# A change to a kernel

A Trainium2 kernel in Tile. Each change is traced through the code before it is run; then its result is given, and at the end why.

## The inputs

From the reference program:

~~~python
D_MODEL = 1024
BATCH = 1
SEQ = 1024
DEPTH = 1
CHUNK = 64
Q_BLOCK = 128
HEAD_DIM = 64
FOX_HEADS = 8
SB_HEADS = 8
FOX_WIDTH = FOX_HEADS * HEAD_DIM
SB_WIDTH = SB_HEADS * HEAD_DIM
MIX_WIDTH = FOX_WIDTH + SB_WIDTH
IN_SPLITS = (FOX_WIDTH, FOX_WIDTH, FOX_WIDTH, FOX_WIDTH, FOX_HEADS,
             SB_WIDTH, SB_WIDTH, SB_WIDTH, SB_WIDTH)
IN_WIDTH = 4 * FOX_WIDTH + FOX_HEADS + 4 * SB_WIDTH
DEEPNORM_ALPHA = (2.0 * DEPTH) ** 0.25
DEEPNORM_BETA = (8.0 * DEPTH) ** -0.25
LN_EPS = 1e-5
kernel_name = "hybrid_fox_stickbreaking_deepnorm_adaln"
_drawn_inputs = setup_inputs
def setup_inputs(seed: int = 0) -> dict:
    key = jax.random.key(seed)
    ks = jax.random.split(key, 16)
    x = jax.random.normal(ks[0], (BATCH, SEQ, D_MODEL), jnp.float32)
    c = jax.random.normal(ks[1], (BATCH, D_MODEL), jnp.float32)
    w_ada = jax.random.normal(ks[2], (DEPTH, D_MODEL, 3 * D_MODEL), jnp.float32) * (0.5 * D_MODEL ** -0.5)
    b_ada = 0.02 * jax.random.normal(ks[3], (DEPTH, 3 * D_MODEL), jnp.float32)
    col_scale = []
    for idx, w in enumerate(IN_SPLITS):
        is_value = idx in (2, 6)
        col_scale.append(jnp.full((w,), DEEPNORM_BETA if is_value else 1.0, jnp.float32))
    col_scale = jnp.concatenate(col_scale)
    w_in = jax.random.normal(ks[4], (DEPTH, D_MODEL, IN_WIDTH), jnp.float32) * (D_MODEL ** -0.5) * col_scale
    b_f = 2.0 + 0.5 * jax.random.normal(ks[5], (DEPTH, FOX_HEADS), jnp.float32)
    w_out = jax.random.normal(ks[6], (DEPTH, MIX_WIDTH, D_MODEL), jnp.float32) * (MIX_WIDTH ** -0.5) * DEEPNORM_BETA
    ln_g = 1.0 + 0.02 * jax.random.normal(ks[7], (DEPTH, D_MODEL), jnp.float32)
    ln_b = 0.02 * jax.random.normal(ks[8], (DEPTH, D_MODEL), jnp.float32)
    return {"x": x, "c": c, "w_ada": w_ada, "b_ada": b_ada, "w_in": w_in, "b_f": b_f,
            "w_out": w_out, "ln_g": ln_g, "ln_b": ln_b}
def setup_inputs(seed=0):
    import zlib
    import numpy as np
    out = dict(_drawn_inputs(seed))
    spreads = {}
    factors = {'b_ada': 8.0, 'b_f': 64.0, 'ln_g': 8.19, 'ln_b': 8.56}
    for name, (base, spread) in spreads.items():
        noise = np.random.default_rng([zlib.crc32(name.encode()), seed]).standard_normal(out[name].shape)
        drawn = base * np.exp(spread * noise) if base else spread * noise
        out[name] = __import__('jax').numpy.asarray(drawn.astype(out[name].dtype))
    for name, factor in factors.items():
        out[name] = (out[name] * factor).astype(out[name].dtype)
    return out
~~~

## The kernel

This version passes the check below. Parts that the changes do not touch are left out, as marked.

~~~python
from contextlib import ExitStack
import concourse.bass as bass
import concourse.tile as tile
from concourse import mybir
from concourse.masks import make_identity
from concourse._compat import with_exitstack
F32 = mybir.dt.float32
F32R = mybir.dt.float32r
AF = mybir.ActivationFunctionType
ALU = mybir.AluOpType
P = 128
SEQ = 1024
D = 1024
NB = 8
NPAIR = 8
HD = 64
EPS = 1e-5
ALPHA = 2.0 ** 0.25
SCALE = HD ** -0.5
MASKED = -1.0e30
BIG = 3.0e38
@with_exitstack
def tile_hybrid_layer(
# ... lines 24 to 34 left out
    b_f: bass.AP,
    w_out: bass.AP,
    ln_g: bass.AP,
    ln_b: bass.AP,
    out: bass.AP,
):
    nc = tc.nc
    cp = ctx.enter_context(tc.tile_pool(name="const", bufs=1))
    sb = ctx.enter_context(tc.tile_pool(name="sb", bufs=1))
    ps = ctx.enter_context(tc.tile_pool(name="ps", bufs=1, space=bass.MemoryType.PSUM))
    dr = ctx.enter_context(tc.tile_pool(name="dr", bufs=1, space=bass.MemoryType.DRAM))
    def big(tag, bufs, name, dt=F32, shape=None):
        return sb.tile(shape or [P, 1024], dt, tag=tag, bufs=bufs, name=name)
    def att_tile(name, dt=F32):
        return big("att", 6, name, dt)
    def pt_tile(which, name, dt=F32R, shape=None):
        return big("pth" if which == 0 else "ptl", 3, name, dt, shape)
    def acc_tile(name):
        return ps.tile([P, 512], F32, tag="acc", bufs=2, name=name)
    def pv_tile(name, other=False):
        return ps.tile([P, 512], F32, tag="fl" if other else "pv", bufs=1, name=name)
    def t_tile(name):
        return ps.tile([P, 512], F32, tag="T", bufs=2, name=name)
    def s_tile(name):
        return ps.tile([P, 2, 512], F32, tag="S", bufs=1, name=name)
    RING = 5
    WARM = (1, 1, 0, 0, 0)
    NORM_ON = {6: nc.vector, 7: nc.vector}
    FROW = 12
    SPACE = 3
    YSPACE = 2
    GATE = 3
    CASTS_FIRST = (2, 7)
    def after(*instructions):
        stack = ExitStack()
        for i in instructions:
            stack.enter_context(tc.issue_after(i.ins))
        return stack
    ident = cp.tile([P, P], F32, tag="ident", name="ident")
    make_identity(nc, ident)
    causal = cp.tile([P, P], F32, tag="causal", name="causal")
    nc.gpsimd.memset(causal, 0.0)
    nc.gpsimd.affine_select(out=causal, in_=causal, pattern=[[-1, P]], base=0,
                            channel_multiplier=1, compare_op=ALU.is_ge, fill=MASKED)
    ones = cp.tile([P, 1], F32, tag="ones", name="ones")
    nc.gpsimd.memset(ones, 1.0)
    half = cp.tile([P, 1], F32R, tag="half", name="half")
    nc.gpsimd.memset(half.bitcast(F32), 0.5)
    qz = [[cp.tile([P, P], F32R, tag=f"qz{h}{b}", name=f"qz{h}{b}") for b in range(2)] for h in range(2)]
    for h in range(2):
        for t in qz[h]:
            nc.gpsimd.memset(t.bitcast(F32), 0.0)
    gate = cp.tile([P, D], F32, tag="gate", name="gate")
    mhalf = cp.tile([P, 1], F32, tag="mhalf", name="mhalf")
    nc.gpsimd.memset(mhalf, -0.5)
    y_dr = dr.tile([NPAIR, P, SEQ], F32, tag="y_dr", name="y_dr")
    OPS = ("B11", "T3", "T2", "T4", "T1", "B21", "B22")
    wo_dr = dr.tile([len(OPS), 2, 2, P, D], F32, tag="wo_dr", name="wo_dr")
    YOPS = ("A11", "S3", "S2", "A22", "S1", "A12", "S4")
    yo_dr = dr.tile([len(YOPS), 2, P, 2, 2, 512], F32, tag="yo_dr", name="yo_dr")
    s_dr = dr.tile([4, P, 512], F32, tag="s_dr", name="s_dr")
    f_dr = dr.tile([8, SEQ], F32, tag="f_dr", name="f_dr")
    def raw_tile(name):
        return sb.tile([P, 528], F32, tag="wraw", bufs=3, name=name)
    def ring_w(key):
        return [sb.tile([P, 528], F32R, tag=tag, bufs=RING, name=f"{tag}_{key}") for tag in ("whi", "wlo")]
    def fetch_w(key, src, n, scale=None, home=None):
        raw = raw_tile(f"raw_{key}")[:, :n]
        nc.sync.dma_start(raw, src)
        if scale is not None:
            nc.gpsimd.tensor_tensor(raw, raw, scale, op=ALU.mult)
        hi, lo = home or ring_w(key)
        nc.gpsimd.tensor_scalar(hi[:, :n], raw, 1.0, 1.0, op0=ALU.mult, op1=ALU.mult)
        nc.gpsimd.tensor_tensor(lo[:, :n], raw, hi.bitcast(F32)[:, :n], op=ALU.subtract)
        return hi, lo
    def fetch_half(p, m, h):
        return fetch_w(f"{p}_{m}_{h}", w_qkg[p, m, h], 512)
    def fetch_m(p, m):
        return [fetch_half(p, m, h) for h in range(2)]
    E = mybir.EngineType
    start_order = tc.manual_schedule(engines={E.PE, E.SP})
    start_order.__enter__()
    c_sb = cp.tile([P, NB], F32, tag="c_sb", name="c_sb")
    nc.scalar.dma_start(c_sb, c_t)
    xt, wss_sb = [], []
    def load_x(t):
        xi = att_tile(f"x_{t}") if t < 6 else pt_tile(0, f"x_{t}", F32)
        nc.sync.dma_start(xi, x[t * P:(t + 1) * P, :])
        xt.append(xi)
    def load_ss(kb):
        t = sb.tile([P, 2, D], F32, tag="v", bufs=3, name=f"wss_{kb}")
        for a in ((0, 1), (1, 2)):
            nc.sync.dma_start(t[:, a[0]:a[1], :], w_ss[kb, :, a[0]:a[1], :])
        wss_sb.append(t)
    bss_sb = cp.tile([P, NB, 2], F32, tag="bss", name="bss_sb")
    sc = cp.tile([P, NB], F32, tag="sc", name="sc")
# ... lines 131 to 133 left out
    for kt in range(NB):
        nc.tensor.matmul(sc_all[:, kt // 4, kt % 4 * P:][:, :P], sc[:, kt:kt + 1].to_broadcast([P, P]), ident,
                         start=True, stop=True)
    powed, joined = [None], {}
    def ln_finish(st, name, with_eps=False):
        mv = sb.tile([P, 2], F32, tag="mv", bufs=3, name=f"mv_{name}")
        joined["last"] = nc.vector.bn_aggr(mv, st)
        rs = sb.tile([P, 2], F32, tag="rs", bufs=3, name=f"rs_{name}")
        var = mv[:, 1:2]
        if not with_eps:
            var = rs[:, 0:1]
            nc.gpsimd.tensor_scalar_add(var, mv[:, 1:2], EPS)
        powed[0] = nc.gpsimd.tensor_tensor(rs[:, 0:1], var, mhalf, op=ALU.pow)
        return mv, rs
    def ln_stats(src, name):
        st = sb.tile([P, 3, 6], F32, tag="st", bufs=3, name=f"st_{name}")[:, :2, :]
        nc.vector.bn_stats(st[:, 0, :], src[:, 0:512])
        nc.vector.bn_stats(st[:, 1, :], src[:, 512:1024])
        return ln_finish(st, name)
    u_hi = [big(f"u{kb}", 1, f"uh_{kb}", F32R) for kb in range(NB)]
    u_lo = [big(f"v{kb}", 1, f"ul_{kb}", F32R) for kb in range(NB)]
    modc = cp.tile([P, NB, 2], F32, tag="modc", name="modc")
    norm = {}
    def norm_stats(t):
        mv, rs = norm[t] = ln_stats(xt[t], f"a{t}")
        joined[t] = joined.pop("last")
        if t not in NORM_ON:
            nc.gpsimd.tensor_scalar(rs[:, 1:2], mv[:, 0:1], rs[:, 0:1], -1.0, op0=ALU.mult, op1=ALU.mult)
    def norm_x(t, a=0, b=D):
        mv, rs = norm[t]
        xs = xt[t][:, a:b]
        if t in NORM_ON:
            return NORM_ON[t].tensor_scalar(xs, xs, mv[:, 0:1], rs[:, 0:1], op0=ALU.subtract, op1=ALU.mult)
        return nc.scalar.activation(xs, xs, AF.Identity, scale=rs[:, 0:1], bias=rs[:, 1:2])
    def mod_term(kb, i):
        w = wss_sb[kb][:, i, :].rearrange("p (a b) -> p a b", a=2)
        return nc.vector.tensor_tensor_reduce(out=w, in0=sc_all, in1=w, op0=ALU.mult, op1=ALU.add, scale=1.0,
                                              scalar=bss_sb[:, kb, i:i + 1], accum_out=modc[:, kb, i:i + 1])
    xT = {}
    def u_turn(kb, a=0, b=512, tp=None, tiles=None):
        tp = xT[kb, a] = tp or t_tile(f"xT_{kb}_{a}")
        for t in tiles or range(a // P, b // P):
            nc.tensor.transpose(tp[:, t * P - a:t * P - a + P], xt[t][:, kb * P:(kb + 1) * P], ident)
    def u_high(kb, a=0, b=512):
        return nc.scalar.activation(u_hi[kb][:, a:b], xT[kb, a][:, :b - a], AF.Identity,
                                    scale=modc[:, kb, 0:1], bias=modc[:, kb, 1:2])
    def u_full(kb, a=0, b=512):
        full = xT[kb, a][:, :b - a]
        return nc.scalar.activation(full, full, AF.Identity, scale=modc[:, kb, 0:1], bias=modc[:, kb, 1:2])
    def u_round(kb, a=0, b=512):
        u_high(kb, a, b)
        return u_full(kb, a, b)
    def u_rest(kb, a=0, b=512):
        return nc.vector.tensor_tensor(u_lo[kb][:, a:b], xT.pop((kb, a))[:, :b - a],
                                       u_hi[kb].bitcast(F32)[:, a:b], op=ALU.subtract)
    def evac_q(p, ch, acc, qst, heads):
        s = slice(ch * 512, ch * 512 + 512)
        for h in heads:
            r = slice(h * HD, h * HD + HD)
            o = slice((1 - h) * HD, (1 - h) * HD + HD)
            nc.scalar.activation(qst[h][r, s], acc[r, :], AF.Copy, scale=SCALE)
            nc.vector.scalar_tensor_tensor(qst[h][o, s], acc[r, :], SCALE, qst[h].bitcast(F32)[r, s],
                                           op0=ALU.mult, op1=ALU.subtract)
# ... lines 197 to 211 left out
    def evac_g(p, ch, acc, sg):
        s = slice(ch * 512, ch * 512 + 512)
        nc.scalar.activation(sg[:, s], acc, AF.Tanh, scale=0.5)
        nc.vector.scalar_tensor_tensor(sg[:, s], sg[:, s], 1.0, acc, op0=ALU.add, op1=ALU.mult)
    def m_step(acc, tiles, kt, ch):
        hi, lo = tiles[kt // 4]
        c = slice((kt % 4) * P, (kt % 4) * P + P)
        s = slice(ch * 512, ch * 512 + 512)
        nc.tensor.matmul(acc, hi[:, c], u_hi[kt][:, s], start=(kt == 0), stop=False)
        nc.tensor.matmul(acc, hi[:, c], u_lo[kt][:, s], start=False, stop=False)
        nc.tensor.matmul(acc, lo[:, c], u_hi[kt][:, s], start=False, stop=(kt == NB - 1))
    qst, kst, klo, sgt, vt = {}, {}, {}, {}, {}
    def make_q(p):
        qst[p] = [big("q", 4, f"q_{p}_{h}", F32R) for h in range(2)]
    def make_k(p):
        kst[p] = [big("k", 4, f"k_{p}_{h}", F32R) for h in range(2)]
        klo[p] = big("kl", 2, f"kl_{p}", F32R)
    def make_g(p):
        sgt[p] = big("sg", 2, f"sg_{p}")
    def evac_m(p, m, ch, acc, heads=(0, 1)):
        if m == 0:
            evac_q(p, ch, acc, qst[p], heads)
        elif m == 1:
            return evac_k(p, ch, acc, kst[p], klo[p], heads)
        else:
            evac_g(p, ch, acc, sgt[p])
    def gen_m(p, m):
        tiles = fetch_m(p, m)
        yield
        (make_q, make_k, make_g)[m](p)
        for ch in ((1, 0) if m == 2 and p >= 4 else (0, 1)):
            acc = acc_tile(f"m_{p}_{m}_{ch}")
            for kt in range(NB):
                m_step(acc, tiles, kt, ch)
                if kt == NB - 1:
                    evac_m(p, m, ch, acc)
                if kt % 2 == 1:
                    yield
    fsb = cp.tile([P, 8, NB], F32, tag="fsb", name="fsb")
    flf = cp.tile([P, 1 + 8 * NB], F32, tag="flf", name="flf")
    nc.gpsimd.memset(flf[:, 0:1], 0.0)
    later = cp.tile([P, 8, NB], F32, tag="later", name="later")
    nc.gpsimd.memset(later, 1.0)
    nc.gpsimd.memset(later[:, :, 0:1], 0.0)
    def make_v(g):
        for p in (2 * g, 2 * g + 1):
            vt[p] = sb.tile([P, NB, 256], F32R, tag="v", bufs=3, name=f"v_{p}")
    v_last = []
    def v_tile(g, t, acc, quarters):
# ... lines 261 to 278 left out
        yield
    def gen_v(g, quarters=None, tiles=range(NB)):
        n = 264 if g == 1 else 256
        if quarters is None:
            quarters = []
            for h in range(4):
                src = w_vf[h] if g == 1 else w_v[g - (g > 1), h]
                quarters.append(fetch_w(f"v{g}_{h}", src, 2 * n))
        yield
        if g:
            make_v(g)
        for t in tiles:
            yield from v_tile(g, t, acc_tile(f"v_{g}_{t}"), quarters)
    def forget_logs():
        ff = fsb.rearrange("p h t -> p (h t)")
        ab = cp.tile([P, 64], F32, tag="fab", name="fab")
        lf = flf[:, 1:]
        nc.scalar.activation(ab, ff, AF.Abs)
        nc.scalar.activation(ab, ab, AF.Sigmoid)
        nc.scalar.activation(ab, ab, AF.Ln)
        nc.gpsimd.tensor_scalar(ff, ff, 0.0, 1.0, op0=ALU.min, op1=ALU.mult)
        nc.gpsimd.tensor_tensor(lf, ff, ab, op=ALU.add)
        return lf
    def forget_rows(lf):
# ... lines 303 to 313 left out
        fc = cp.tile([P, 64], F32, tag="fab", name="fc")
# ... lines 315 to 322 left out
    def load_fb(hh):
        fb[hh] = att_tile(f"fb_{hh}")
        nc.scalar.dma_start(fb[hh], f_dr[hh:hh + 1, :].to_broadcast([P, SEQ]))
# ... lines 326 to 329 left out
    def att_query(u):
        p, h, i = u
        zq[u] = z = qz[h][turn[h] % 2]
        turn[h] += 1
        r = slice(h * HD, h * HD + HD)
        nc.scalar.copy(z[r, :], qst[p][h].bitcast(F32)[r, i * P:i * P + P])
    def att_causal(u):
        p, h, i = u
        if p >= 4:
            f = fb[2 * (p - 4) + h]
            dg = slice(i * P, i * P + P)
            nc.vector.tensor_tensor(f[:, dg], f[:, dg], ps_causal[0][:, :P] if ps_causal else causal, op=ALU.add)
    def att_scores(u, following):
# ... lines 343 to 351 left out
        S = s_tile(f"S_{p}_{h}_{i}")
# ... lines 353 to 357 left out
        if p >= 4:
            a = att_tile(f"a_{p}_{h}_{i}")
            nl = sb.tile([P, 2], F32, tag="nl", bufs=4, name=f"nl_{p}_{h}_{i}")
# ... lines 361 to 407 left out
    def att_pv(p, h, j):
        acc = pv_tile(f"pv_{p}_{h}_{j}")
        last = 2 * j + 1
        def product(part, kb, m=P, start=False, stop=False):
            pt = st_pt[p, h, j, kb // 4][part]
            q0 = P if kb == last else 0
            nc.tensor.matmul(acc[:m, q0:256], vt[p][:, kb, h * P:h * P + m], pt[:, kb % 4, q0:],
                             start=start, stop=stop)
# ... lines 416 to 427 left out
        tm = yt = sb.tile([P, 256], F32, tag="ty", bufs=2, name=f"ty_{p}_{h}_{j}")
# ... lines 429 to 431 left out
        nc.sync.dma_start(y_dr[p, r, qs], yt[r, :])
    def chain(gens):
        for g in gens:
            yield from g
    def beside(main, side):
        for x_ in main:
            next(side, None)
            yield
        for _ in side:
            pass
    START = ((0, 0), (0, 1), (0, 2), (1, 0), (1, 1))
    NW = 4
    xt_early = t_tile("xT_early")
    acc0 = [t_tile("st_q0"), acc_tile("st_k0"), acc_tile("st_g0"), pv_tile("st_q1"), pv_tile("st_k1", True)]
    raw_w, split, split_at, used = {}, {}, {}, [0]
    raws = []
    def start_raw(n):
        if used[0] % 2 == 0:
            raws.append(big("qk"[len(raws) // 4], 4, f"raws_{len(raws)}"))
        a = used[0] % 2 * 512
        used[0] += n
        return raws[-1][:, a:a + n * 512]
    def load_w4(kb, n=1):
        raw = start_raw(n).rearrange("p (m c) -> p m c", m=NW)
        src = w_qkg.rearrange("p m h k c -> (p m) h k c")[0:NW, kb // 4, :, kb % 4 * P:(kb % 4 + n) * P]
        nc.sync.dma_start(raw, src.rearrange("m k c -> k m c"))
        for d in range(n):
            raw_w["k", kb + d] = raw[:, :, d * P:(d + 1) * P]
    def load_w1(h):
        raw = start_raw(1)
        nc.sync.dma_start(raw, w_qkg[START[NW][0], START[NW][1], h])
        raw_w["h", h] = raw.rearrange("p (m c) -> p m c", m=4)
    def start_split(key):
        n = len(split)
        if n < RING:
            hi, lo = ring_w(f"st{n}")
        else:
            home = (pt_tile(1, f"hw_{n}") if n < RING + 3 else pt_tile(0, f"hw_{n}") if n == RING + 3
                    else big("sg", 2, f"hw_{n}", F32R))
            hi, lo = home[:, :512], home[:, 512:]
        split[key] = hi, lo
        h3, l3 = (t[:, :512].rearrange("p (m c) -> p m c", m=4) for t in (hi, lo))
        first = nc.gpsimd.tensor_scalar(h3, raw_w[key], 1.0, 1.0, op0=ALU.mult, op1=ALU.mult) if key == ("k", 0) \
            else nc.scalar.copy(h3, raw_w[key])
        split_at[key] = (first,
                         nc.gpsimd.tensor_tensor(l3, raw_w[key], h3.bitcast(F32), op=ALU.subtract))
    def start_steps(ns, accs, kb, a=0, b=512, parts=(0, 1)):
        s = slice(a, b)
        w = {}
        for n in ns:
            hi, lo = split[("k", kb) if n < NW else ("h", kb // 4)]
            at = n if n < NW else kb % 4
            w[n] = hi[:, at * P:at * P + P], lo[:, at * P:at * P + P]
        if 0 in parts:
            turns = [(n, x) for n in ns for x in range(2)] if kb else [(n, x) for x in range(2) for n in ns]
# ... lines 487 to 491 left out
    def busy(n):
        for _ in range(n):
            nc.tensor.matmul(acc0[NW].rearrange("p (a b) -> p a b", a=4), ident,
                             ident.rearrange("p (a b) -> p a b", a=1).to_broadcast([P, 4, P]),
                             start=True, stop=True)
# ... lines 497 to 514 left out
    FIRST = 256
# ... lines 516 to 524 left out
    with after(mod_term(1, 0)):
        rest = u_rest(0)
    with after(rest):
        mod_term(1, 1)
    with after(rounded):
        norm_x(3, FIRST, D)
    start_split(("k", 1))
    load_ss(4)
    load_w4(4, 2)
    for p in range(2):
        make_q(p)
        make_k(p)
    ALL = range(NW + 1)
    v0_w, v0_raw = {}, {}
    spare = big("sg", 2, "v0_w2", F32R)
    v0_home = {2: (spare[:, :512], spare[:, 512:]),
               3: [sb.tile([P, 528], F32R, tag="wraw", bufs=3, name=f"v0_w3_{x}")[:, :512] for x in range(2)]}
    def v0_load(n):
        if n == 0:
            home = sb.tile([P, 4, 512], F32R, tag="v", bufs=3, name="v0_home")
            v0_home.update({m: (home[:, 2 * m], home[:, 2 * m + 1]) for m in range(2)})
        v0_raw[n] = start_raw(1)
        nc.sync.dma_start(v0_raw[n], w_v[0, n])
    def v0_split(n):
        hi, lo = v0_w[n] = v0_home[n]
        nc.scalar.copy(hi, v0_raw[n])
        nc.gpsimd.tensor_tensor(lo, v0_raw[n], hi.bitcast(F32), op=ALU.subtract)
    for kb in range(NB):
        last = kb == NB - 1
        if last:
            start_steps(ALL[:2], acc0, kb)
            for n in range(2):
# ... lines 557 to 570 left out
        with after(*sums):
            rest = u_rest(kb + 1)
        if kb + 2 < NB:
            with after(rest):
                mod_term(kb + 2, 1)
        if kb == 0:
# ... lines 577 to 605 left out
        if kb == 6:
            with after(rest):
                for t in (6, 7):
                    norm_stats(t)
            make_v(0)
    wg = {}
    def load_gate(kt):
        wg[kt] = att_tile(f"wg_{kt}")
        nc.sync.dma_start(wg[kt], w_gate[kt])
    def gate_term(kt, h):
        s = slice(h * 512, h * 512 + 512)
        if kt == 0:
            nc.gpsimd.tensor_scalar(gate[:, s], wg[kt][:, s], sc[:, 0:1], 1.0, op0=ALU.mult, op1=ALU.mult)
        else:
            nc.gpsimd.tensor_scalar(wg[kt][:, s], wg[kt][:, s], sc[:, kt:kt + 1], 1.0, op0=ALU.mult, op1=ALU.mult)
            nc.gpsimd.tensor_tensor(gate[:, s], gate[:, s], wg[kt][:, s], op=ALU.add)
    def gen_gate():
        parts = [pt_tile(0, f"gate_{x}") for x in range(2)]
        nc.scalar.copy(parts[0], gate)
        nc.gpsimd.tensor_tensor(parts[1], gate, parts[0].bitcast(F32), op=ALU.subtract)
        for _ in range(GATE):
            yield
        for h in range(2):
            s = slice(h * 512, h * 512 + 512)
            gp = t_tile(f"gate_{h}")
            for part in range(2):
                nc.tensor.matmul(gp, half.to_broadcast([P, P]), parts[part][:, s], start=(part == 0), stop=(part == 1))
            nc.vector.scalar_tensor_tensor(gate[:, s], bg[:, s], 0.5, gp, op0=ALU.mult, op1=ALU.add)
            yield
    def late_round(kb):
        u_turn(kb, 512, 1024)
        return u_round(kb, 512, 1024), u_rest(kb, 512, 1024)
    make_g(0)
    late_acc = s_tile("st_late")
    def v_first(t, acc):
        for _ in v_tile(0, t, acc, v0_w):
            pass
    v_first(0, late_acc[:, 0, :])
    with after(*v_last):
        for t in (5, 6, 7):
            norm_x(t)
    v_first(1, t_tile("v_0_1"))
    v_first(2, late_acc[:, 1, :])
    late_round(0)
    rounded = late_round(1)
    v_first(3, acc_tile("v_0_3"))
    acc1 = [late_acc[:, 0, :], late_acc[:, 1, :]]
    evacs = [(2, 0), (3, 0), (3, 1), (4, 0), (4, 1)]
    for kb in range(NB):
        if kb + 2 < NB:
            rounded = late_round(kb + 2)
        start_steps(range(2), acc1, kb, 512, 1024)
        if kb < 4:
            load_gate(kb)
            gate_term(kb, 0)
            gate_term(kb, 1)
        if kb == 3:
            v0_w.update((n, fetch_w(f"v0_{n}b", w_v[0, n], 512)) for n in (2, 3))
            for kt in range(4, NB):
                load_gate(kt)
                gate_term(kt, 0)
                gate_term(kt, 1)
            bg = pt_tile(1, "bg", F32)
            nc.sync.dma_start(bg, b_gate.to_broadcast([P, D]))
        if kb < len(evacs):
            n, h = evacs[kb]
# ... lines 672 to 674 left out
    for n in range(5):
# ... lines 676 to 679 left out
        if n == 2:
            floor.append(ps.tile([P, 512], F32, tag="fl", bufs=1, name="floor"))
            nc.vector.memset(floor[0][:, :512 - P], 0.0)
            nc.scalar.copy(floor[0][:, 512 - P:], ident)
    bf_sb = cp.tile([P, 8], F32, tag="bf", name="bf_sb")
    nc.sync.dma_start(bf_sb, b_f.to_broadcast([P, 8]))
    start_order.__exit__(None, None, None)
    pe_order = tc.manual_schedule(engines={E.PE})
    pe_order.__enter__()
    def gen_forget():
        logs = forget_logs()
        for _ in range(FROW):
            yield
        yield from forget_rows(logs)
    wop = {}
    def load_op(name, jp, tags):
        o = OPS.index(name)
        pair = []
        for x_ in range(2):
            tag = tags[x_]
            t = big(tag, {"q": 4, "k": 4, "pth": 3, "ptl": 3}.get(tag, 1), f"w{name}_{jp}_{x_}", F32R)
            nc.sync.dma_start(t.bitcast(F32), wo_dr[o, x_, jp])
            pair.append(t)
        wop[name, jp] = pair
    def w_of(name, j, a=0, b=512):
        at = j % 2 * 512
        return (t[:, at + a:at + b] for t in wop[name, j // 2])
    LOW, HIGH = slice(0, 512), slice(512, 1024)
    def take(key, src):
        raw = raw_tile(f"raw_{key}")[:, :512]
        nc.sync.dma_start(raw, src)
        return raw
    def less(out, a, b):
        nc.vector.tensor_tensor(out, a, b, op=ALU.subtract)
        return out
    def cast(hi, lo, raw, engine=None):
        nc.scalar.copy(hi, raw)
        (engine or nc.gpsimd).tensor_tensor(lo, raw, hi.bitcast(F32), op=ALU.subtract)
    def gen_split_out():
        def fetch(pr, h, key):
            s = slice(h * 512, h * 512 + 512)
            raw = take(f"o{key}", w_out[pr * P:(pr + 1) * P, s])
            nc.gpsimd.tensor_tensor(raw, raw, gate[:, s], op=ALU.mult)
            return raw
        def store(name, j, raw):
            hi, lo = (t[:, :512] for t in ring_w(f"o{name}{j}"))
            cast(hi, lo, raw)
            at = slice(j % 2 * 512, j % 2 * 512 + 512)
            for x_, t in enumerate((hi, lo)):
                nc.sync.dma_start(wo_dr[OPS.index(name), x_, j // 2, :, at], t.bitcast(F32))
        def pause(n=SPACE):
            for _ in range(n):
                yield
        for j in range(4):
            cur = fetch(j, 0, f"a{j}")
            store("B11", j, cur)
            yield from pause()
            new = fetch(j, 1, f"b{j}")
            cur = less(new, new, cur)
            store("T1", j, cur)
            yield from pause()
            new = fetch(4 + j, 1, f"c{j}")
            store("B22", j, new)
            cur = less(new, new, cur)
            yield from pause()
            store("T2", j, cur)
            yield from pause()
            new = fetch(j, 0, f"d{j}")
            store("T3", j, less(new, cur, new))
            yield from pause()
            new = fetch(4 + j, 0, f"e{j}")
            store("B21", j, new)
            new = less(new, new, cur)
            yield from pause()
            store("T4", j, new)
            yield from pause()
    def y_stage(name, j, raw, engine=None):
        hi, lo = (t[:, :512] for t in ring_w(f"y{name}{j}"))
        cast(hi, lo, raw, engine or nc.vector)
        for x_, t in enumerate((hi, lo)):
            nc.sync.dma_start(yo_dr[YOPS.index(name), j // 2, :, j % 2, x_], t.bitcast(F32))
    def gen_y_first():
        for j in range(4):
            a = take(f"A11{j}", y_dr[j, :, LOW])
            y_stage("A11", j, a)
            for _ in range(YSPACE):
                yield
            b = take(f"A21{j}", y_dr[j, :, HIGH])
            less(b, a, b)
            nc.sync.dma_start(s_dr[j], b)
            y_stage("S3", j, b)
            for _ in range(YSPACE):
                yield
    def until(steps):
        while done[0] < steps:
            yield
    def gen_y_pair(j, space):
        a = take(f"A22{j}", y_dr[4 + j, :, HIGH])
        y_stage("A22", j, a)
        yield
        b = take(f"A21{j}", y_dr[j, :, HIGH])
        nc.vector.tensor_tensor(b, a, b, op=ALU.add)
        y_stage("S1", j, b)
        for _ in range(space):
            yield
        b = take(f"S3{j}", s_dr[j])
        less(b, a, b)
        y_stage("S2", j, b)
        for _ in range(space):
            yield
        a = take(f"A12{j}", y_dr[4 + j, :, LOW])
        y_stage("A12", j, a)
        yield
        less(b, a, b)
        y_stage("S4", j, b)
        for _ in range(space):
            yield
    lgb = {}
    def load_ln():
        lgb[0] = [att_tile(f"ln_{x_}") for x_ in "gb"]
        nc.sync.dma_start(lgb[0][0], ln_g.to_broadcast([P, D]))
        nc.sync.dma_start(lgb[0][1], ln_b.to_broadcast([P, D]))
    ps_ln = []
    def ln_to_psum():
        both = s_tile("ps_gain")
        ps_ln.append([both[:, c, :] for c in range(2)])
        ps_ln.append([t_tile(f"ps_bias_{c}") for c in range(2)])
        for i in range(2):
            for c in range(2):
                nc.scalar.copy(ps_ln[i][c], lgb[0][i][:, c * 512:c * 512 + 512])
    yop = {}
    def y_big(name, jp):
        t = yop[name, jp] = sb.tile([P, 2, 2, 512], F32R, tag="v", bufs=3, name=f"y{name}_{jp}")
        nc.sync.dma_start(t.bitcast(F32), yo_dr[YOPS.index(name), jp])
        for d in range(2):
            yop[name, 2 * jp + d, "t"] = [t[:, d, x_, :] for x_ in range(2)]
    def y_two(name, jp, tags, parts=2):
        o = YOPS.index(name)
        pair = []
        for x_, tag in enumerate(tags):
            t = big(tag, 4 if tag in "qk" else 1, f"y{name}_{jp}_{x_}", F32R)
            t3 = t.rearrange("p (a b) -> p a b", a=2)
            nc.sync.dma_start(t3.bitcast(F32)[:, :parts], yo_dr[o, jp, :, :parts, x_])
            pair.append(t3)
        for d in range(2):
            yop[name, 2 * jp + d, "t"] = [t[:, d] for t in pair]
    def y_ring(name, j, load=True):
        pair = yop[name, j, "t"] = [t[:, :512] for t in ring_w(f"{name}_{j}")]
        if load:
            for x_, t in enumerate(pair):
                nc.sync.dma_start(t.bitcast(F32), yo_dr[YOPS.index(name), j // 2, :, j % 2, x_])
    held = []
    def last_pair_low():
        a = take("A22_3", y_dr[7, :, HIGH])
        y_stage("A22", 3, a, nc.gpsimd)
        b = take("A21_3", y_dr[3, :, HIGH])
        nc.gpsimd.tensor_tensor(b, a, b, op=ALU.add)
        y_stage("S1", 3, b, nc.gpsimd)
        b = take("S3_3", s_dr[3])
        less(b, a, b)
        y_ring("S2", 3, False)
        cast(*yop["S2", 3, "t"], b)
        held.append(b)
    def last_pair_high(c):
        s2 = held[0]
        if len(held) == 1:
            held.append(raw_tile("A12_3"))
            y_ring("S4", 3, False)
        a = held[1]
        nc.sync.dma_start(a[:, c], y_dr[7, :, c])
        cast(*(t[:, c] for t in yop["A12", 3, "t"]), a[:, c])
        nc.gpsimd.tensor_tensor(s2[:, c], a[:, c], s2[:, c], op=ALU.subtract)
        cast(*(t[:, c] for t in yop["S4", 3, "t"]), s2[:, c])
    def block_step(acc, yname, wname, t, j, a=0, b=512):
        yh, yl = (v[:, t * P:(t + 1) * P] for v in yop[yname, j, "t"])
        hi, lo = w_of(wname, j, a, b)
        acc = acc[:, :b - a]
        nc.tensor.matmul(acc, yh, hi, start=j == 0, stop=False)
        nc.tensor.matmul(acc, yl, hi, start=False, stop=False)
        nc.tensor.matmul(acc, yh, lo, start=False, stop=j == 3)
    lower, upper, c1, u2 = {}, {}, {}, []
    def load_rows(t):
        lower[t] = big("k" if t < 2 else "q", 4, f"r_{4 + t}")
        nc.sync.dma_start(lower[t], x[(4 + t) * P:(5 + t) * P, :])
    def load_upper(t):
        upper[t] = att_tile(f"r_{t}")
        nc.sync.dma_start(upper[t], x[t * P:(t + 1) * P, :])
    def add_to(r, s, acc):
        nc.vector.tensor_tensor(r[:, s], r[:, s], acc, op=ALU.add)
    stats = {}
    def row_stats(r, t, h, s, n=2):
        if h == 0:
            stats[t] = sb.tile([P, 3, 6], F32, tag="st", bufs=3, name=f"st_b{t}")[:, :n, :]
        nc.vector.bn_stats(stats[t][:, h, :], r[:, s])
    def lower_done(t):
        r, row = lower[t], 4 + t
        def small(name):
            return sb.tile([P, 2], F32, tag="rs", bufs=3, name=f"{name}_{row}")
        sums, rs, squares = small("sums"), small("rs"), [pv_tile(f"sq_{x_}_{row}", x_) for x_ in range(2)]
        mv = sb.tile([P, 2], F32, tag="mv", bufs=3, name=f"mv_{row}")
        nc.scalar.activation(r, r, AF.Identity, accum_out=sums[:, 0:1])
        nc.gpsimd.tensor_scalar(mv[:, 0:1], sums[:, 0:1], -1.0 / D, 1.0, op0=ALU.mult, op1=ALU.mult)
        for x_, s in enumerate((LOW, HIGH)):
            nc.scalar.activation(squares[x_], r[:, s], AF.Square, bias=mv[:, 0:1],
                                 accum_out=(sums[:, 1:2], mv[:, 1:2])[x_])
        nc.gpsimd.tensor_tensor(rs[:, 0:1], sums[:, 1:2], mv[:, 1:2], op=ALU.add)
        nc.gpsimd.tensor_scalar(rs[:, 0:1], rs[:, 0:1], 1.0 / D, EPS, op0=ALU.mult, op1=ALU.add)
        nc.gpsimd.tensor_tensor(rs[:, 0:1], rs[:, 0:1], mhalf, op=ALU.pow)
        nc.gpsimd.tensor_tensor(rs[:, 1:2], mv[:, 0:1], rs[:, 0:1], op=ALU.mult)
        nc.scalar.activation(r, r, AF.Identity, scale=rs[:, 0:1], bias=rs[:, 1:2])
    def lower_out(t):
        r, row = lower[t], 4 + t
        for s in (LOW, HIGH):
            nc.gpsimd.tensor_tensor(r[:, s], r[:, s], lgb[0][0][:, s], op=ALU.mult)
            nc.vector.tensor_tensor(r[:, s], r[:, s], lgb[0][1][:, s], op=ALU.add)
        nc.sync.dma_start(out[row * P:(row + 1) * P, :], r)
    def upper_start(t):
        for s, part in ((LOW, c1[t // 2][:, t % 2 * 512:][:, :512]), (HIGH, u2[t // 2][:, t % 2])):
            nc.vector.scalar_tensor_tensor(upper[t][:, s], upper[t][:, s], ALPHA, part,
                                           op0=ALU.mult, op1=ALU.add)
    def upper_done(t):
        r = upper[t]
        final = t == 0
        mv, rs = ln_finish(stats[t], f"b{t}", with_eps=final)
        for a, b in ((0, 512), (512, 832)) if final else ((0, 512), (512, 1024)):
# ... lines 905 to 907 left out
            nc.vector.scalar_tensor_tensor(r[:, a:b], r[:, a:b], rs[:, 0:1], bias,
                                           op0=ALU.mult, op1=ALU.add)
            nc.sync.dma_start(out[t * P:(t + 1) * P, a:b], r[:, a:b])
        if final:
            e = slice(832, 1024)
            nc.gpsimd.tensor_scalar(rs[:, 1:2], mv[:, 0:1], rs[:, 0:1], -1.0, op0=ALU.mult, op1=ALU.mult)
            nc.scalar.activation(r[:, e], r[:, e], AF.Identity, scale=rs[:, 0:1], bias=rs[:, 1:2])
            nc.gpsimd.tensor_tensor(r[:, e], r[:, e], lgb[0][0][:, e], op=ALU.mult)
            nc.vector.tensor_tensor(r[:, e], r[:, e], ps_ln[1][1][:, 832 - 512:], op=ALU.add)
            nc.sync.dma_start(out[t * P:(t + 1) * P, e], r[:, e])
    def gen_first_half():
        for p0 in (0, 2):
# ... lines 920 to 945 left out
    def product(acc, yname, wname, t):
        for j in range(4):
            block_step(acc, yname, wname, t, j)
            yield
    def gen_second_half():
        u2[:] = [pt_tile(x_, f"u2_{x_}", F32, [P, 2, 512]) for x_ in range(2)]
        for p0 in (0, 2):
            ts = (p0, p0 + 1)
            for t in ts:
                acc = acc_tile(f"p6_{t}")
                yield from product(acc, "S2", "T2", t)
                nc.vector.tensor_tensor(u2[t // 2][:, t % 2], c1[t // 2][:, t % 2 * 512:][:, :512], acc, op=ALU.add)
                for s in (LOW, HIGH):
                    add_to(lower[t], s, u2[t // 2][:, t % 2])
            if p0 == 2:
                for jp in range(2):
                    load_op("B22", jp, (("u6", "v6"), ("u7", "v7"))[jp])
                for j in range(3):
                    y_ring("S4", j)
            for t in ts:
                acc = acc_tile(f"p4_{t}")
                yield from product(acc, "A22", "T4", t)
                add_to(lower[t], LOW, acc)
            for t in ts:
                acc = acc_tile(f"p5_{t}")
                yield from product(acc, "S1", "T1", t)
                add_to(lower[t], HIGH, acc)
                add_to(u2[t // 2], t % 2, acc)
                lower_done(t)
# ... lines 975 to 979 left out
    def gen_last():
        for t in range(3, -1, -1):
            final = t == 0
            if not final:
                lower_out({3: 2, 2: 3}.get(t)) if t > 1 else None
            acc = acc_tile(f"p2_{t}")
            for j in range(4):
                block_step(acc, "A12", "B21", t, j)
                yield
            add_to(upper[t], LOW, acc)
            groups = ((0, 256), (256, 512)) if final else ((0, 512),)
            row_stats(upper[t], t, 0, LOW, 1 + len(groups))
            if final:
                nc.gpsimd.tensor_scalar_add(stats[t][:, 0, 2:3], stats[t][:, 0, 2:3], EPS * D)
            for g, (a, b) in enumerate(groups):
                acc = acc_tile(f"p3_{t}_{a}")
                for j in range(4):
                    block_step(acc, "S4", "B22", t, j, a=a, b=b)
                    yield
                s = slice(512 + a, 512 + b)
                add_to(upper[t], s, acc[:, :b - a])
                row_stats(upper[t], t, 1 + g, s)
            upper_done(t)
    def gen_last_g(p):
        tiles = fetch_m(p, 2)
        yield
        make_g(p)
        accs = [acc_tile(f"m_{p}_2_{ch}") for ch in range(2)]
        for kt in range(NB):
            for ch in (1, 0):
                m_step(accs[ch], tiles, kt, ch)
            if kt == NB - 1:
                for ch in (1, 0):
                    evac_m(p, 2, ch, accs[ch])
            name, jp = (("B11", 0), ("B11", 1), ("T3", 0), ("T3", 1), ("S3", 0), ("S3", 1), ("T2", 0), ("T2", 1))[kt]
            (y_two if name == "S3" else load_op)(name, jp, (f"u{kt}", f"v{kt}"))
            yield
    fillers = chain([
        beside(chain([gen_v(0, v0_w, range(4, NB)), gen_m(1, 2)]), gen_gate()),
        gen_m(2, 0), gen_m(2, 1), gen_v(1),
        beside(chain([gen_m(2, 2), gen_m(3, 0), gen_m(3, 1), gen_m(3, 2)]), gen_forget()),
        beside(chain([gen_m(4, 0), gen_m(4, 1), gen_v(2),
                      gen_m(4, 2), gen_m(5, 0), gen_m(5, 1), gen_m(5, 2),
                      gen_m(6, 0), gen_m(6, 1), gen_v(3), gen_m(6, 2),
                      gen_m(7, 0), gen_m(7, 1)]),
               chain([gen_split_out(), gen_y_first(), until(168), gen_y_pair(0, 2), until(203), gen_y_pair(1, 2)])),
        gen_last_g(7),
    ])
    FILL = (18, 36, 34, 34, 36, 36, 29, 8)
    LEAD = 2
    LAG = 2
    W0 = 100.0
    OUT0 = 4
    TAIL = (2, 2, 2, 2, 2, 2, 4, 4, 4, 4, 8)
    G7 = 6
    PREP = {0: lambda: y_big("A11", 0), 3: lambda: y_big("A11", 1), 11: last_pair_low,
            6: lambda: y_ring("S2", 0), 7: lambda: y_ring("S2", 1), 8: lambda: y_ring("S2", 2)}
    third = gen_y_pair(2, 1)
    done = [0]
    def fill(want):
        while done[0] < want:
            done[0] += 1
            next(fillers, None)
    def order(p):
        if p < 4:
            return [(p, h, i) for h in range(2) for i in range(NB)]
        if p < NPAIR - 1:
            return [(p, h, i) for h in range(2) for i in reversed(range(NB))]
        return [(p, h, i + d) for i in reversed(range(0, NB, 2)) for h in range(2) for d in (1, 0)]
    units = [u for p in range(NPAIR) for u in order(p)]
    want = [0.0]
    for p in range(NPAIR):
        size = [W0 + u[2] + 1 for u in order(p)]
# ... lines 1053 to 1060 left out
    LAST = 16 * (NPAIR - 1)
    tail = chain([gen_first_half(), gen_second_half(), gen_last()])
    for k in range(len(units) + LAG + 1):
        if k < len(units):
# ... lines 1065 to 1069 left out
            with after(*last_evac if k == 0 else ()):
                att_scores(units[k], units[k + 1] if k + 1 < len(units) else None)
            if k == 16 * 4 - 1:
                ps_causal.append(ps.tile([P, 512], F32, tag="fl", bufs=1, name="ps_causal"))
# ... lines 1074 to 1079 left out
        fill(want[2 * k + LEAD + 1])
        while ready:
            att_pv(*ready.pop(0))
        if LAG <= k < len(units) + LAG:
            u = units[k - LAG]
            att_transpose(u)
            seen.add(u)
            if (u[0], u[1], u[2] ^ 1) in seen:
                ready.append((u[0], u[1], u[2] // 2))
        fill(want[2 * k + LEAD + 2])
        if k >= LAST + OUT0:
            for _ in range(TAIL[min(k - LAST - OUT0, len(TAIL) - 1)]):
                next(tail, None)
        if 3 <= k - LAST < 7:
            load_rows(k - LAST - 3)
        if 2 <= k - LAST < 9:
            next(third, None)
        if k - LAST in PREP:
            PREP[k - LAST]()
    load_ln()
    for jp in range(2):
        load_op("B21", jp, ("pth", "ptl"))
        y_two("A12", jp, ("qk"[jp],) * 2, 2 - jp)
    for t in range(4):
        load_upper(t)
    last_pair_high(slice(256, 512))
    last_pair_high(slice(0, 256))
    for _ in tail:
        pass
    pe_order.__exit__(None, None, None)
_OUTS = [((1024, 1024), 'float32')]
def _layout(i):
    import numpy as np
    w_ada, b_ada, w_in, w_out = (np.asarray(i[k])[0] for k in ('w_ada', 'b_ada', 'w_in', 'w_out'))
    a = {}
    a['x'] = np.asarray(i['x'])[0]
    a['c_t'] = np.asarray(i['c']).reshape(8, 128).T
    a['b_ss'] = np.stack([b_ada[1024:2048].reshape(8, 128), b_ada[:1024].reshape(8, 128)], 2).transpose(1, 0, 2)
    a['b_gate'] = b_ada[None, 2048:]
    ss = np.stack([w_ada[:, 1024:2048], w_ada[:, :1024]], 0).reshape(2, 1024, 8, 128)
    a['w_ss'] = ss.transpose(2, 3, 0, 1)
    a['w_gate'] = w_ada[:, 2048:].reshape(8, 128, 1024)
    base = {'q': (2056, 0), 'k': (2568, 512), 'v': (3080, 1024), 'g': (3592, 1536)}
    def cols(n, p):
        o = base[n][p // 4] + (p % 4) * 128
        return w_in[:, o:o + 128]
    m = np.stack([np.stack([cols(n, p) for n in 'qkg'], 0) for p in range(8)], 0)
    a['w_qkg'] = m.reshape(8, 3, 2, 4, 128, 128).transpose(0, 1, 2, 4, 3, 5).reshape(8, 3, 2, 128, 512)
    def quarter(w):
        n = w.shape[1]
        return w.reshape(4, 2, 128, n).transpose(0, 2, 1, 3).reshape(4, 128, 2 * n)
# ... lines 1131 to 1133 left out
    a['b_f'] = np.asarray(i['b_f'])
    a['w_out'] = np.concatenate([w_out[512:], w_out[:512]], 0)
    a['ln_g'] = np.asarray(i['ln_g'])
    a['ln_b'] = np.asarray(i['ln_b'])
    return a
def kernel(**inputs):
    import numpy as _np
    import concourse.bacc as _bacc
    import concourse.tile as _tile
    from concourse import mybir as _mybir
    from concourse.bass_utils import run_bass_kernel_spmd as _run
    nc = _bacc.Bacc("TRN2", target_bir_lowering=False, num_devices=1, dynamic_dma_scratch_size=2048)
    arrays, args = {}, []
    for name, v in _layout(inputs).items():
        a = _np.ascontiguousarray(v)
        arrays[f"in_{name}_dram"] = a
        args.append(nc.dram_tensor(f"in_{name}_dram", a.shape, _mybir.dt.from_np(a.dtype), kind="ExternalInput").ap())
    for i, (shape, dtype) in enumerate(_OUTS):
        dt = _mybir.dt.from_np(_np.dtype(dtype))
        args.append(nc.dram_tensor(f"out_{i}_dram", shape, dt, kind="ExternalOutput").ap())
# ... lines 1154 to 1158 left out
~~~

## The check

Each version is built for the chip and then run in the instruction-level simulator with its race detector on. The run must end, and the outputs must be finite and agree with the reference within bounds. A version can fail by a data race, a semaphore race, a deadlock, NaN or inf, wrong values, a read of memory that it has not written, or a refusal by the build. The simulator fills memory that was never written with NaN and refuses most reads of bytes that still belong to an earlier tile. Tile gives a tile its slot at its first write; tiles of one tag take their slots in the order in which the code first writes them, while other ready work may be reordered; a deadlock over slots is found when the kernel is built.

## Change 1, to the kernel above

~~~diff
--- before.py
+++ after.py
@@ -61,8 +61,7 @@
     WARM = (1, 1, 0, 0, 0)
     NORM_ON = {6: nc.vector, 7: nc.vector}
     FROW = 12
-    SPACE = 3
-    YSPACE = 2
+    SPACE = (1, 2)
     GATE = 3
     CASTS_FIRST = (2, 7)
     def after(*instructions):
@@ -84,7 +83,6 @@
     for h in range(2):
         for t in qz[h]:
             nc.gpsimd.memset(t.bitcast(F32), 0.0)
-    gate = cp.tile([P, D], F32, tag="gate", name="gate")
     mhalf = cp.tile([P, 1], F32, tag="mhalf", name="mhalf")
     nc.gpsimd.memset(mhalf, -0.5)
     y_dr = dr.tile([NPAIR, P, SEQ], F32, tag="y_dr", name="y_dr")
@@ -537,8 +535,9 @@
     ALL = range(NW + 1)
     v0_w, v0_raw = {}, {}
     spare = big("sg", 2, "v0_w2", F32R)
+    home3 = big("gate", 1, "v0_w3", F32R)
     v0_home = {2: (spare[:, :512], spare[:, 512:]),
-               3: [sb.tile([P, 528], F32R, tag="wraw", bufs=3, name=f"v0_w3_{x}")[:, :512] for x in range(2)]}
+               3: [home3[:, x * 512:x * 512 + 512] for x in range(2)]}
     def v0_load(n):
         if n == 0:
             home = sb.tile([P, 4, 512], F32R, tag="v", bufs=3, name="v0_home")
@@ -649,6 +648,7 @@
     late_round(0)
     rounded = late_round(1)
     v_first(3, acc_tile("v_0_3"))
+    gate = big("gate", 1, "gate")
     acc1 = [late_acc[:, 0, :], late_acc[:, 1, :]]
     evacs = [(2, 0), (3, 0), (3, 1), (4, 0), (4, 1)]
     for kb in range(NB):
@@ -715,85 +715,114 @@
     def cast(hi, lo, raw, engine=None):
         nc.scalar.copy(hi, raw)
         (engine or nc.gpsimd).tensor_tensor(lo, raw, hi.bitcast(F32), op=ALU.subtract)
+    def pause(n):
+        for _ in range(n):
+            yield
+    def send(where, pair):
+        for x_, t in enumerate(pair):
+            nc.sync.dma_start(where[x_], t.bitcast(F32))
     def gen_split_out():
-        def fetch(pr, h, key):
-            s = slice(h * 512, h * 512 + 512)
-            raw = take(f"o{key}", w_out[pr * P:(pr + 1) * P, s])
-            nc.gpsimd.tensor_tensor(raw, raw, gate[:, s], op=ALU.mult)
-            return raw
-        def store(name, j, raw):
-            hi, lo = (t[:, :512] for t in ring_w(f"o{name}{j}"))
-            cast(hi, lo, raw)
+        rest = [None]
+        def scaled(raw, h):
+            nc.gpsimd.tensor_tensor(raw, raw, gate[:, HIGH if h else LOW], op=ALU.mult)
+        def load(pr, h, key):
+            return take(f"o{key}", w_out[pr * P:(pr + 1) * P, HIGH if h else LOW])
+        def split(name, j, raw):
+            pair = [t[:, :512] for t in ring_w(f"o{name}{j}")]
+            cast(*pair, raw)
             at = slice(j % 2 * 512, j % 2 * 512 + 512)
-            for x_, t in enumerate((hi, lo)):
-                nc.sync.dma_start(wo_dr[OPS.index(name), x_, j // 2, :, at], t.bitcast(F32))
-        def pause(n=SPACE):
-            for _ in range(n):
-                yield
+            rest[0] = ([wo_dr[OPS.index(name), x_, j // 2, :, at] for x_ in range(2)], pair)
+        def flush():
+            if rest[0]:
+                send(*rest[0])
+            rest[0] = None
         for j in range(4):
-            cur = fetch(j, 0, f"a{j}")
-            store("B11", j, cur)
-            yield from pause()
-            new = fetch(j, 1, f"b{j}")
+            cur = load(j, 0, f"a{j}")
+            yield from pause(SPACE[0])
+            scaled(cur, 0)
+            split("B11", j, cur)
+            yield from pause(SPACE[1])
+            flush()
+            new = load(j, 1, f"b{j}")
+            yield from pause(SPACE[0])
+            scaled(new, 1)
             cur = less(new, new, cur)
-            store("T1", j, cur)
-            yield from pause()
-            new = fetch(4 + j, 1, f"c{j}")
-            store("B22", j, new)
+            split("T1", j, cur)
+            yield from pause(SPACE[1])
+            flush()
+            new = load(4 + j, 1, f"c{j}")
+            yield from pause(SPACE[0])
+            scaled(new, 1)
+            split("B22", j, new)
             cur = less(new, new, cur)
-            yield from pause()
-            store("T2", j, cur)
-            yield from pause()
-            new = fetch(j, 0, f"d{j}")
-            store("T3", j, less(new, cur, new))
-            yield from pause()
-            new = fetch(4 + j, 0, f"e{j}")
-            store("B21", j, new)
+            yield from pause(SPACE[1])
+            flush()
+            split("T2", j, cur)
+            yield from pause(SPACE[1])
+            flush()
+            new = load(j, 0, f"d{j}")
+            yield from pause(SPACE[0])
+            scaled(new, 0)
+            split("T3", j, less(new, cur, new))
+            yield from pause(SPACE[1])
+            flush()
+            new = load(4 + j, 0, f"e{j}")
+            yield from pause(SPACE[0])
+            scaled(new, 0)
+            split("B21", j, new)
             new = less(new, new, cur)
-            yield from pause()
-            store("T4", j, new)
-            yield from pause()
-    def y_stage(name, j, raw, engine=None):
-        hi, lo = (t[:, :512] for t in ring_w(f"y{name}{j}"))
-        cast(hi, lo, raw, engine or nc.vector)
-        for x_, t in enumerate((hi, lo)):
-            nc.sync.dma_start(yo_dr[YOPS.index(name), j // 2, :, j % 2, x_], t.bitcast(F32))
+            yield from pause(SPACE[1])
+            flush()
+            split("T4", j, new)
+            yield from pause(SPACE[1])
+            flush()
+    def y_cast(name, j, raw, engine=None):
+        pair = [t[:, :512] for t in ring_w(f"y{name}{j}")]
+        cast(*pair, raw, engine or nc.vector)
+        return [yo_dr[YOPS.index(name), j // 2, :, j % 2, x_] for x_ in range(2)], pair
     def gen_y_first():
         for j in range(4):
             a = take(f"A11{j}", y_dr[j, :, LOW])
-            y_stage("A11", j, a)
-            for _ in range(YSPACE):
-                yield
             b = take(f"A21{j}", y_dr[j, :, HIGH])
+            yield
+            one = y_cast("A11", j, a)
             less(b, a, b)
+            yield
+            send(*one)
+            one = y_cast("S3", j, b)
+            yield
+            send(*one)
             nc.sync.dma_start(s_dr[j], b)
-            y_stage("S3", j, b)
-            for _ in range(YSPACE):
-                yield
+            yield
     def until(steps):
         while done[0] < steps:
             yield
-    def gen_y_pair(j, space):
+    def gen_y_pair(j, engine=None):
         a = take(f"A22{j}", y_dr[4 + j, :, HIGH])
-        y_stage("A22", j, a)
-        yield
         b = take(f"A21{j}", y_dr[j, :, HIGH])
-        nc.vector.tensor_tensor(b, a, b, op=ALU.add)
-        y_stage("S1", j, b)
-        for _ in range(space):
-            yield
+        yield
+        one = y_cast("A22", j, a, engine)
+        (engine or nc.vector).tensor_tensor(b, a, b, op=ALU.add)
+        yield
+        send(*one)
+        one = y_cast("S1", j, b, engine)
+        yield
+        send(*one)
         b = take(f"S3{j}", s_dr[j])
+        yield
         less(b, a, b)
-        y_stage("S2", j, b)
-        for _ in range(space):
-            yield
+        one = y_cast("S2", j, b, engine)
+        yield
+        send(*one)
         a = take(f"A12{j}", y_dr[4 + j, :, LOW])
-        y_stage("A12", j, a)
-        yield
+        yield
+        one = y_cast("A12", j, a, engine)
         less(b, a, b)
-        y_stage("S4", j, b)
-        for _ in range(space):
-            yield
+        yield
+        send(*one)
+        one = y_cast("S4", j, b, engine)
+        yield
+        send(*one)
     lgb = {}
     def load_ln():
         lgb[0] = [att_tile(f"ln_{x_}") for x_ in "gb"]
@@ -831,10 +860,12 @@
     held = []
     def last_pair_low():
         a = take("A22_3", y_dr[7, :, HIGH])
-        y_stage("A22", 3, a, nc.gpsimd)
         b = take("A21_3", y_dr[3, :, HIGH])
+        one = y_cast("A22", 3, a, nc.gpsimd)
+        send(*one)
         nc.gpsimd.tensor_tensor(b, a, b, op=ALU.add)
-        y_stage("S1", 3, b, nc.gpsimd)
+        one = y_cast("S1", 3, b, nc.gpsimd)
+        send(*one)
         b = take("S3_3", s_dr[3])
         less(b, a, b)
         y_ring("S2", 3, False)
@@ -1022,7 +1053,7 @@
                       gen_m(4, 2), gen_m(5, 0), gen_m(5, 1), gen_m(5, 2),
                       gen_m(6, 0), gen_m(6, 1), gen_v(3), gen_m(6, 2),
                       gen_m(7, 0), gen_m(7, 1)]),
-               chain([gen_split_out(), gen_y_first(), until(168), gen_y_pair(0, 2), until(203), gen_y_pair(1, 2)])),
+               chain([gen_split_out(), gen_y_first(), until(168), gen_y_pair(0), until(203), gen_y_pair(1)])),
         gen_last_g(7),
     ])
     FILL = (18, 36, 34, 34, 36, 36, 29, 8)
@@ -1034,7 +1065,7 @@
     G7 = 6
     PREP = {0: lambda: y_big("A11", 0), 3: lambda: y_big("A11", 1), 11: last_pair_low,
             6: lambda: y_ring("S2", 0), 7: lambda: y_ring("S2", 1), 8: lambda: y_ring("S2", 2)}
-    third = gen_y_pair(2, 1)
+    third = gen_y_pair(2, nc.gpsimd)
     done = [0]
     def fill(want):
         while done[0] < want:
@@ -1092,7 +1123,7 @@
                 next(tail, None)
         if 3 <= k - LAST < 7:
             load_rows(k - LAST - 3)
-        if 2 <= k - LAST < 9:
+        if 1 <= k - LAST < 10:
             next(third, None)
         if k - LAST in PREP:
             PREP[k - LAST]()
~~~

### Trace

1. Hunks in order.
 - `SPACE`/`YSPACE` become `SPACE = (1, 2)`.
 - `gate` leaves the const pool (4096 bytes per partition).
 - `home3 = big("gate", 1, "v0_w3", F32R)` replaces two `wraw` tiles as home of V quarter 3.
 - `gate = big("gate", 1, "gate")` is made after `v_first(3, ...)`, in the same one-slot tag.
 - `gen_split_out`, `gen_y_first`, `gen_y_pair` are rewritten: loads go ahead of a yield, stores follow a later one. They touch `wraw` (3), `whi`/`wlo` (5), `wo_dr`, `yo_dr`, `s_dr`.
 - `last_pair_low` uses `y_cast` plus `send`.
 - The `gen_y_pair` calls lose `space`; the third gets `nc.gpsimd` and a window of `1 <= k - LAST < 10`.

2. Names. Do old names survive? `YSPACE` and `y_stage` were used only in replaced bodies, as printed. `split`, `rest` and `load` inside `gen_split_out` are local to it, so the outer `split` dict is not shadowed for `start_steps`. `gate` is a free variable of `gate_term`, `gen_gate` and `scaled`; the first call, `gate_term(kb, 0)` at kb=0, follows the assignment. `LOW, HIGH` are assigned before any generator that uses them runs. Nothing is missing.

3. Space. Const loses 1024*4 = 4096 bytes; `sb` gains one `gate` slot of 4096; `wraw` stays at three. The total is unchanged.

4. Shared `gate` slot. Is `v0_w3` still read once `gate` is written? Its writers are `v0_split(3)` (scalar copy, gpsimd subtract) into `home3[:, :512]` and `home3[:, 512:]`, both halves complete. Its readers are that gpsimd subtract, which reads hi, and the V matmuls of `v_first(0)` to `v_first(3)`, all emitted before `gate = big(...)`. Tiles 4 to 7 run in `gen_v(0, v0_w, range(4, NB))`, a generator whose body starts later, after `v0_w.update(... for n in (2, 3))` at kb==3 has replaced entry 3 by ring tiles. So no later reader reaches `home3`. The first write of `gate`, the `kt == 0` branch, waits for those accessors.

5. Can that wait form a cycle? `gate_term(0, 0)` on gpsimd needs the matmuls of `v_first(3)`, which precede the loop in the manual PE order. SP then holds `load_gate(4..7)`, which need `att` slots, freed by earlier gate terms or by transposes of x. Those gate terms wait on their own loads and on earlier PE work. The `fetch_w` raws at kb==3 now find `wraw` not held by V weights, which only loosens the start. No later PE instruction feeds `v_first(3)`. Both halves of `gate` are first written at kt=0, so the accumulation reads written bytes.

6. Values in `gen_split_out`, j=0. `cur` = W11·g, split B11; `new` = W12·g, less gives W12−W11, split T1; c: split B22 of `new`, then `less(new, new, cur)`, T2 of it; d: `less(new, cur, new)`, T3; e: B21, then `less(new, new, cur)`, T4. This is the old arithmetic. Is any store dropped by overwriting `rest[0]`? Seven splits per j, each followed by `pause(SPACE[1])` and `flush()` before the next split, T4 included. For j=3, `at` and `j // 2` are fixed when `split` runs. Every piece is stored.

7. Step counts. v_tile is partly left out; with two yields per tile the fillers sum to 18+18+17+36+133+9 = 231, which equals the sum of `FILL`. So the side chain begins near step 90. `gen_split_out` now yields 4·(5·3+2·2) = 76 times, formerly 84; `gen_y_first` yields 16, as before. So `gen_y_first` starts near 165 instead of 173, and `gen_y_pair(0)` near 181 instead of 189.
 Question: are `y_dr` rows written by then? Pairs 0 to 3 end with cumulative fill 122, plus a few units of lag. Pair 4 ends at 158 plus about four units of 2.25 steps, near 167; the guard `until(168)` agrees, and 181 lies past it. `gen_y_pair(1)` still starts at `until(203)` and loads A12 five yields later, exactly as the old spacing 1+2+2 did. It then needs eight yields, to about 211, before main ends near 222. Closed by the guards.

8. Third pair, now one unit earlier. LAST=112, first call at k=113. Pair 6 runs units 96 to 111 with i descending; for h=1, j=2 uses units 106 and 107, the latter transposed at k=109, its `att_pv` at k=110. So `y_dr[6, :, HIGH]` precedes the load at 113. The LOW half's last unit 111 is transposed at 113 and its `att_pv` runs at 114; A12 is loaded on call 6, k=118. The generator has eight yields and the window gives nine calls (1 to 9); the ninth runs the final `send` of S4. Without it S4 would be unwritten, so the count matters and it fits.

9. Readers of the later sends. A22 j=2 is sent on call 3 (k=115), S1 on call 4 (116), S2 on call 6 (118), A12 on call 8 (120), S4 on call 9 (121). `PREP[8]` reads S2_2 at k=120: after. A12 is loaded after the loop. S4 is loaded by `y_ring("S4", j)` in the second half when `p0 == 2`. The tail has taken 12 steps by k=121, and a single p0 of the second half already costs 24, so this is later. A22 and S1 are loaded in gen_first_half, left out; a load of their whole second pair needs j=3, written by `last_pair_low` at k=123, after j=2.

10. `wraw` slots. Does holding loads across yields use up three? `gen_split_out` holds at most `cur` and `new`; main fetches pass through the third slot. Each such raw is freed by its gpsimd split into a ring slot; ring slots are freed by sends already dependent only on their cast, or by matmuls earlier in PE order. Four quarters of `gen_v` pass one by one. `gen_y_first` holds a and b; the old b goes with sends already written. `gen_y_pair` holds two. `last_pair_low` has A22_3, A21_3, then S3_3: three, and A21_3 is freed by the S1 cast. No tile's release waits on a later tile that its own slot blocks.

11. Ring slots at the end. S2_0, S2_1, S2_2 stay from k-LAST 6, 7, 8; A12 (call 7) and S4 (call 8) are interleaved and transient, leaving by their sends. Then A22_3, S1_3 transient, S2_3 stays (four), S4_0 makes five, as before the change. Delayed sends still come from independent DMAs, and SP is outside the manual order by then.

12. Engines. gpsimd takes `tensor_tensor` on SBUF tiles only; the Trainium skill's PSUM page bars that engine from PSUM, and none of these operands are there. Overwrites after casts (`less(b, a, b)` following `y_cast`) are tracked tile accesses, and the DRAM tiles are pool tiles with tracked write-then-read.

13. Weighing. No fault was found. The riskiest access is the first write of `gate` over V quarter 3, closed by `v0_w.update(...)` and the tile release; next is the moved first call of the third pair, closed by `att_pv` at k=110. What remains is the left-out first half. The forecast is a pass.

Verdict before the run: it passes the check (chance of passing: 86 in 100).

### Result

The version passed the check.

## Why change 1 passed

A near version deadlocked:

~~~text
DeadlockException: Deadlock detected!
Tile v0_w3_250 (needed by I-455, InstTensorTensor from kernel.py::549) is waiting for a slot of tag 'gate' of pool 'sb' (bufs=1); all of that tag's slots are held by v0_w3_249.
Tile S_0_0_0_950 (needed by I-951, InstMatmult from kernel.py::353) is waiting for a slot of tag 'S' of pool 'ps' (bufs=1); all of that tag's slots are held by st_late_541.
Tile wg_4_772 (needed by I-773, InstDMACopy from kernel.py::612) is waiting for a slot of tag 'att' of pool 'sb' (bufs=6); all of that tag's slots are held by wg_0_690, wg_1_710, wg_2_732, wg_3_754, x_4_356, x_5_361.
[cut]
~~~

From that version to this one:

~~~diff
--- before.py
+++ after.py
@@ -536,6 +536,7 @@
     v0_w, v0_raw = {}, {}
     spare = big("sg", 2, "v0_w2", F32R)
+    home3 = big("gate", 1, "v0_w3", F32R)
     v0_home = {2: (spare[:, :512], spare[:, 512:]),
-               3: [big("gate", 1, "v0_w3", F32R)[:, x * 512:x * 512 + 512] for x in range(2)]}
+               3: [home3[:, x * 512:x * 512 + 512] for x in range(2)]}
     def v0_load(n):
         if n == 0:
~~~

The change could most easily have broken at the one-slot tag `gate`, which now serves the last early V quarter and then the gate itself. `home3 = big("gate", 1, "v0_w3", F32R)` is called once; the list takes two 512-column slices of that single tile. So `v0_split(3)` writes hi and lo into one slot, and `gate` claims it later: `gate = big("gate", 1, "gate")` stands after `v_first(3, ...)`, and `v0_w.update(...)` at `kb == 3` gives the remaining V tiles other homes.

The near version called `big(...)` inside the comprehension, once per `x`. That made two tiles, each sliced to a half. The message shows it: `v0_w3_250`, needed by I-455 (InstTensorTensor, likely the lo subtract in `v0_split`), waits for the tag's only slot, held by `v0_w3_249`. The hi tile is likely released only after V matmuls that come, in the manual PE order, behind or among those needing lo. The waits on `S` and on `wg_4` likely follow from that stop; the message is cut and prints no full cycle.

The deciding rule, from the message: tiles of one tag share `bufs` slots, and each `tile()` result takes its own. Tile found this while building, so no program reached a chip.

The trace in hindsight. Step 4 decided it: it names `home3[:, :512]` and `home3[:, 512:]` as halves of one tile and places the readers before `gate`; step 5 then rules out a cycle through the release. Recounted: the fillers give 18+35+36+133+9 = 231; `gen_split_out` yields 4·19 = 76; the third pair has eight yields and nine calls, k=113 to 121; the tail has taken 6·2 = 12 steps. Step 7 guessed two yields per tile for the left-out `v_tile`; step 4 rests on the unprinted call of `v0_split`, step 9 partly on the left-out `gen_first_half`. The pass settles these doubts for the simulator.

To carry over. When weights move into a tag with one buffer, count the `tile()` calls rather than the slices: two tiles that must be live together cannot share one slot. Then check that the tag's next owner is first written only after work that does not depend on it.
